# A change to a kernel

A Trainium2 kernel in raw Bass. Each change is traced through the code before it is run; then its result is given, and at the end why.

## The inputs

From the reference program:

~~~python
D_MODEL = 1024
BATCH = 1
SEQ = 256
DEPTH = 2
DEC_BATCH = 8
DEC_SEQ = 4
PAST_LEN = 2048
PAGE_SIZE = 128
GLA_HEADS = 4
GLA_DK = D_MODEL // 2
GLA_DV = D_MODEL
GLA_HDK = GLA_DK // GLA_HEADS
GLA_HDV = GLA_DV // GLA_HEADS
GLA_GATE_RANK = 16
GLA_TAU = 16.0
GLA_CHUNK = 64
GLA_SPLITS = [GLA_DK, 2 * GLA_DK, 2 * GLA_DK + GLA_DV, 2 * GLA_DK + 2 * GLA_DV]
GLA_IN = 2 * GLA_DK + 2 * GLA_DV + GLA_GATE_RANK
D_RNN = 1280
RG_BLOCKS = 8
RG_BLOCK = D_RNN // RG_BLOCKS
CONV_W = 4
RG_C = 8.0
PEER_HEADS = 8
PEER_NKEYS = 128
PEER_N = PEER_NKEYS * PEER_NKEYS
PEER_DQ = 256
PEER_DHALF = PEER_DQ // 2
PEER_TOPK = 16
PEER_TOKEN_BLOCK = 256
EPS = 1e-6
N_GLA = (DEPTH + 1) // 2
N_RG = DEPTH // 2
kernel_name = 'hybrid_gla_rglru_peer_step'
~~~

The reference program's inputs, by name, type and shape:

~~~text
x_prompt: float32 [1, 256, 1024]
x_sample: float32 [8, 4, 1024]
c_prompt: float32 [1, 1024]
c_sample: float32 [8, 1024]
state_gla: float32 [1, 8, 4, 128, 256]
state_rglru_h: float32 [1, 8, 1280]
state_rglru_conv: float32 [1, 8, 3, 1280]
ada_w: float32 [2, 1024, 6144]
ada_b: float32 [2, 6144]
norm_mix_g: float32 [2, 1024]
norm_ffn_g: float32 [2, 1024]
gla_w_in: float32 [1, 1024, 3088]
gla_w_gate2: float32 [1, 16, 512]
gla_b_gate: float32 [1, 512]
gla_onorm_g: float32 [1, 256]
gla_w_out: float32 [1, 1024, 1024]
rg_w_in: float32 [1, 1024, 2560]
rg_conv_w: float32 [1, 4, 1280]
rg_conv_b: float32 [1, 1280]
rg_w_a: float32 [1, 8, 160, 160]
rg_b_a: float32 [1, 1280]
rg_w_x: float32 [1, 8, 160, 160]
rg_b_x: float32 [1, 1280]
rg_lambda: float32 [1, 1280]
rg_w_out: float32 [1, 1280, 1024]
peer_w_q: float32 [2, 1024, 2048]
peer_sub_keys: float32 [2, 8, 2, 128, 128]
peer_u: float32 [2, 16384, 1024]
peer_v: float32 [2, 16384, 1024]
final_norm_g: float32 [1024]
~~~

## The kernel

This version passes the check below. Parts that the changes do not touch are left out, as marked.

~~~python
from contextlib import ExitStack
import concourse.bass as bass
from concourse import mybir
F32 = mybir.dt.float32
F32R = mybir.dt.float32r
U32 = mybir.dt.uint32
BF16 = mybir.dt.bfloat16
ALU = mybir.AluOpType
ACT = mybir.ActivationFunctionType
AX_X = mybir.AxisListType.X
P = 128
D = 1024
KD = D // P
SEQ = 256
NB, NT = 8, 4
T = SEQ + NB * NT
NSEQ = 1 + NB
EPS = 1e-6
HEADS, HDV = 4, 256
CH = 64
NCH = SEQ // CH
# ... lines 22 to 27 left out
GROUPS = SEQ // 2
LATE = GROUPS // 2
# ... lines 30 to 81 left out
MIX_ROW = {7: (2, 0), 9: (2, 1), 13: (3, 0), 15: (3, 1), 18: (4, 0), 19: (4, 1)}
# ... lines 83 to 107 left out
def build_step(nc, xt, ct, par, con, ada, gla_in, w_lr, w_gate2, gla_out, wq, keys, u_tab, u_rows, v_tab, rg_in, gates,
               rg_out, rg_tail, gla_state, h_state, conv_state,
               y_out, gla_p_out, gla_s_out, h_out, conv_p_out, conv_s_out):
    with ExitStack() as ctx:
        def sb(name, shape, dt=F32):
            return ctx.enter_context(nc.sbuf_tensor(name, shape, dt))
        def sem(name):
            return ctx.enter_context(nc.semaphore(name))
        hid_hi = sb("hid_hi", [P, KD, T], F32R)
        hid_lo = sb("hid_lo", [P, KD, T], F32R)
        raw = sb("raw", [P, RING, D])
        w_hi = sb("w_hi", [P, 2, D], F32R)
        w_lo = sb("w_lo", [P, 2, D], F32R)
# ... lines 121 to 124 left out
        mod = sb("mod", [P, 2, 6, KD, NSEQ])
        parm = sb("parm", [P, PAR_N])
        const = sb("const", [P, 2 * P])
        cond = sb("cond", [P, KD, NSEQ])
        coef = sb("coef", [P, KD, NSEQ])
# ... lines 130 to 133 left out
        def area(at, *dims, dt=F32, parts=P):
            n = 1
            for d in dims:
                n *= d
            v = arena[0:parts, at:at + n]
            if dt != F32:
                v = v.bitcast(dt)
            if len(dims) == 2:
                return v.rearrange("p (a b) -> p a b", a=dims[0])
            if len(dims) == 3:
                return v.rearrange("p (a b c) -> p a b c", a=dims[0], b=dims[1])
            return v
        acts = area(0, NKEY, SEQ)
        h_rep, mix_acc = area(32768, D), area(32768, D)
        picked = [area(33792 + D * b, D) for b in range(GRING)]
        v_rows = v_tab.rearrange("l i j d -> (l i j) d")
        x2 = area(0, KD, T)
# ... lines 151 to 176 left out
        q_own = area(6912, NB, P + NT)[:, :, 0:P].rearrange("p b (h t) -> p b h t", h=HEADS)[:, :, :, 0:NT]
# ... lines 178 to 187 left out
        mult = xb
# ... lines 189 to 193 left out
        tmp_s = area(20320, RT, NB, NT)
        hl_out = area(20640, RT, NSEQ)
# ... lines 196 to 203 left out
        pa_f = area(18816, SLOTS)
        pb_f = area(18944, SLOTS)
        pa = area(19072, SLOTS, dt=U32)
        pb = area(19200, SLOTS, dt=U32)
        slot = area(19328, 3, SLOTS)
        ssum = area(19712, 2, PH)
        scor = [area(19776, 16, NKEY), area(21824, 16, NKEY), area(23872, 4, NKEY)]
        cand = area(24384, PH, 256)
        val = area(26432, 16, TOPK)
        idx = area(26688, 16, TOPK, dt=U32)
        best = area(26944, PH, TOPK)
        slot_s = area(27072, 3, PICKS)
        pick_id, pick_w = sel_i[:, 0, SEQ:T].bitcast(U32), sel_i[:, 1, SEQ:T]
# ... lines 217 to 224 stand in the diff
        def ccol(name, parts=P):
            lo, hi = CON_COLS[name]
            return const[0:parts, lo:hi] if hi <= 2 * P else const_gla[0:parts, lo - 2 * P:hi - 2 * P]
        ident, iota = ccol("ident"), ccol("iota")
        pu = ctx.enter_context(nc.psum_tensor("pu", [P, 4, 512], F32))
        pm = ctx.enter_context(nc.psum_tensor("pm", [P, 4, 512], F32))
        raw_full = [sem(f"raw_full{s}") for s in range(RING)]
        hi_done = sem("hi_done")
        lo_done = sem("lo_done")
        split_used = sem("split_used")
        raw_used = sem("raw_used")
        gate_used = sem("gate_used")
        pu_evac = sem("pu_evac")
        x_ready = sem("x_ready")
        y_done = sem("y_done")
        inv_ready = sem("inv_ready")
        coef_ready = sem("coef_ready")
        smp_own = sem("smp_own")
        smp_ready = sem("smp_ready")
        smp_low = sem("smp_low")
        u_gelu = sem("u_gelu")
        u_prod = sem("u_prod")
        x_out = sem("x_out")
        x_back = sem("x_back")
# ... lines 249 to 254 stand in the diff
        hrep_done = sem("hrep_done")
        dot_ready = sem("dot_ready")
        dot_done = sem("dot_done")
        sgelu_ready = sem("sgelu_ready")
        swa_ready = sem("swa_ready")
        scaled_ready = sem("scaled_ready")
        mix_added = sem("mix_added")
        vec = sem("vec")
        act_own = sem("act_own")
        (consts_in, ones_set, cond_ready, side_in, sq_ready, sum_ready, mean_ready, root_ready, hid_ready, hh_ready,
         hl_ready) = [sem(n) for n in (
            "consts_in", "ones_set", "cond_ready", "side_in", "sq_ready", "sum_ready", "mean_ready", "root_ready",
            "hid_ready", "hh_ready", "hl_ready")]
        (lr_ready, lrt_ready, z_ready, absz_ready, minz_ready, log_ready, cum_ready, exps_ready, dend_ready,
         edend_ready, ke_ready, q_ready, qk_ready, tr_ready, tr_evac, sc_ready, sc_masked, qm_zero, qm_ready,
         kem_ready, os_ready, os_evac, o_ready, o_evac, ds_ready, s_new, st_in, st_used, stn_ready, st_out,
         omean_ready, oroot_ready, oinv_ready, osc_ready, otr_ready, og_ready, og_low, gla_p_done) = [sem(n) for n in (
# ... lines 272 to 276 left out
        (rg_side, conv_ready, tanh_ready, exp_a_ready, sqrt_ready, sp_ready, gelu_y, lame_ready, hs_ready, hg_ready) = [
            sem(n) for n in ("rg_side", "conv_ready", "tanh_ready", "exp_a_ready", "sqrt_ready", "sp_ready", "gelu_y",
                             "lame_ready", "hs_ready", "hg_ready")]
        (key_in, s_ready, s_evac, shift_ready, exp_ready, slot_ready, slot_t, sel_ready, oh_ready, oh_used,
         eq_ready, ob_act, ob_vec, abs_done, w_made, wh_ready, w_ready, lo_pool, ada_row_ready, ada_tr, mod_ready,
         out_ready, outs_done) = [sem(n) for n in (
# ... lines 283 to 288 left out
        TR = [("v0", 0, 2), ("v0", 1, 3), ("v0", 2, 0), ("v0", 3, 1), ("ke", 0, 2), ("kes", 0, 3), ("ke", 1, 0), ("ke", 2, 1),
# ... lines 290 to 292 left out
        O_BANK = [3, 2, 3, 2]
# ... lines 294 to 321 left out
        def _(sp_):
            for n, name in enumerate(order):
# ... lines 324 to 334 left out
                if name[:2] == "wq":
                    sp_.wait_ge(x_ready, KD + 2 * KD * int(name[2]))
# ... lines 337 to 345 left out
                elif name[:2] == "uv":
# ... lines 347 to 374 left out
                    sp_.dma_start(x2, x_keep).then_inc(x_back, 16)
# ... lines 376 to 386 left out
        def _(pool):
            def norm_samples(n, lay, j_shift):
# ... lines 389 to 400 left out
                pool.tensor_tensor(h_s, h_s, shift_s, ALU.add).then_inc(smp_ready, 1)
# ... lines 402 to 464 left out
            pool.memset(area(6912, NB * (P + NT)), 0.0).then_inc(qm_zero, 1)
# ... lines 466 to 505 left out
        def _(act):
            own = [0]
            def link(ins):
                own[0] += 1
                ins.then_inc(act_own, 1)
                act.wait_ge(act_own, own[0])
# ... lines 512 to 520 left out
            def ada_half(g, half, acc):
                if half == 0:
                    act.wait_ge(raw_used, KD * (g + 1))
                if g or half:
                    act.wait_ge(ada_tr, 2 * g + half)
                act.activation(ada_row[:], acc[:, half * P:half * P + P], ACT.Copy).then_inc(ada_row_ready, 1)
# ... lines 527 to 543 left out
            def high(s4, s2, full):
                act.wait_ge(raw_full[s4], full)
                act.activation(w_hi[:, s2, :], raw[:, s4, :], ACT.Copy).then_inc(hi_done, 1)
            def project(name, dest):
                total, m0, n0 = counts[name], SPLIT[name], STREAM[name]
                def group(i, first):
                    for s in range(2 if first else 0, 4):
                        act.wait_ge(split_used, i * 4 + (m0 + s - 1))
                        if not (first and s < 2):
                            act.activation(dest[:, i * 4 + (s - 2), :], pu[:, (s - 2) % 4, 0:T], ACT.Copy).then_inc(pu_evac, 1)
# ... lines 554 to 558 left out
                for s in range(2):
                    act.wait_ge(split_used, m0 + total - 1 + s)
                    act.activation(dest[:, total - 2 + s, :], pu[:, 2 + s, 0:T], ACT.Copy).then_inc(pu_evac, 1)
# ... lines 562 to 575 left out
            def square(n, kk):
                if n:
                    act.wait_ge(x_ready, (n - 1) * KD + kk + 1)
                act.activation(hid[:, kk, :], x[:, kk, :], ACT.Square).then_inc(sq_ready, 1)
            def norm_high(n, lay, j_shift):
                for kk in range(KD):
                    if kk == 2:
                        act.wait_ge(smp_ready, n + 1)
                        act.activation(hid_hi[:, :, SEQ:T], hid[:, :, SEQ:T], ACT.Copy).then_inc(hh_ready, 1)
                    act.wait_ge(hid_ready, n * KD + kk + 1)
                    if n == 0:
                        act.activation(hid_hi[:, kk, 0:SEQ], hid[:, kk, 0:SEQ], ACT.Copy).then_inc(hh_ready, 1)
                    else:
                        act.activation(hid_hi[:, kk, 0:SEQ], hid[:, kk, 0:SEQ], ACT.Identity,
                                       bias=mod[:, lay, j_shift, kk, 0:1]).then_inc(hh_ready, 1)
# ... lines 591 to 605 left out
            def peer(lay):
# ... lines 607 to 612 left out
                for n in range(9):
                    act.wait_ge(s_ready, lay * 9 + n + 1)
                    act.activation(scor[n // 4][:, 4 * (n % 4):4 * (n % 4) + 4, :],
                                   pm[:, n % 4, :].rearrange("p (a n) -> p a n", a=4), ACT.Copy).then_inc(s_evac, 1)
                act.wait_ge(hrep_ready, lay + 1)
                for half in range(2):
                    last = act.activation(h_rep[:, half * 512:half * 512 + 512], pm[:, 1 + half, :], ACT.Copy)
# ... lines 620 to 623 left out
                def gelu(tile, s):
                    act.activation(acts[:, bass.ds(tile, 1), :], pu[:, s % 4, 0:SEQ].unsqueeze(1),
                                   ACT.Gelu_apprx_tanh).then_inc(pu_evac, 1)
                def gelu_in_place(s):
                    act.activation(pu[:, s % 4, 0:SEQ], pu[:, s % 4, 0:SEQ], ACT.Gelu_apprx_tanh).then_inc(u_gelu, 1)
# ... lines 629 to 682 left out
                def weight_high(tile, s):
                    act.activation(hid_lo[:, s % 4, 0:SEQ].unsqueeze(1), acts[:, bass.ds(tile, 1), :], ACT.Copy).then_inc(wh_ready, 1)
                def v_step(c):
# ... lines 686 to 695 left out
                    if c == 2:
                        act.wait_ge(u_prod, (lay + 1) * LATE)
# ... lines 698 to 701 left out
                def sample_step(c):
                    for n in DOT_SUM_AT.get(c, ()):
                        act.wait_ge(dot_ready, lay * PICKS + n + 1)
                        act.activation(picked[n % GRING], picked[n % GRING], ACT.Copy,
# ... lines 706 to 709 left out
                    for n in MIX_SCALE_AT.get(c, ()):
# ... lines 711 to 713 left out
                        act.activation(src if n else mix_acc, src, ACT.Identity,
                                       scale=pick_wa[:, n:n + 1]).then_inc(scaled_ready, 1)
                if lay == 0:
# ... lines 717 to 720 left out
                    for n in range(LATE):
                        u_late_ada(n)
                else:
                    u_early(0, True)
                    for first, last, tt in ((1, 7, 0), (7, 10, 1), (10, 13, 2), (13, 16, None)):
                        with act.Fori(first, last) as i:
                            u_early(i, False)
                        if tt is not None:
                            softmax_exp(tt)
                    u_late(0, True)
                    with act.Fori(1, LATE // 4) as i:
                        u_late(i, False)
# ... lines 733 to 738 stand in the diff
            norm_root(0)
            ada_out(0, 2)
            for c in range(2):
                next_high(0, c)
            norm_high(0, 0, 0)
            def evac(n):
                act.wait_ge(tr_ready, n + 1)
                kind, c, bank = TR[n]
                rows, width = 64, 256 if kind == "kes" else 512
                dst = {"v0": lambda: v_tok[:, c, 0:512], "v1": lambda: v_tok[:, c, 512:1024], "ke": lambda: ke_tok[:, c, :],
                       "vs": lambda: v_s, "kes": lambda: ke_s}[kind]()
                act.activation(dst, pm[0:rows, bank, 0:width], ACT.Copy).then_inc(tr_evac, 1)
            def o_copy(c):
                act.wait_ge(o_ready, c + 1)
                act.activation(o_sq[c], pm[:, O_BANK[c], :], ACT.Square)
                act.activation(o_tok[c], pm[:, O_BANK[c], :], ACT.Copy).then_inc(o_evac, 1)
            def gate_step(j):
                if j == 5:
                    act.wait_ge(lr_ready, 1)
                    act.activation(lr_t, pm[0:RANK, 0, 0:T], ACT.Copy).then_inc(lrt_ready, 1)
# ... lines 759 to 776 left out
            def out_tile(t):
                act.wait_ge(split_used, SPLIT["gla_in"] + t + 1)
                act.activation(proj[:, t, :], pu[:, t % 2, 0:T], ACT.Copy if t < 16 else ACT.Silu).then_inc(pu_evac, 1)
            for j in range(24):
# ... lines 781 to 784 left out
                if j in MIX_ROW:
                    g, half = MIX_ROW[j]
                    ada_half(g, half, pu[:, ADA_BANK[g], :])
# ... lines 788 to 792 left out
                if j == 20:
# ... lines 794 to 796 left out
                    act.activation(o_sq[NCH], pu[:, 3, 0:HDV], ACT.Square)
                    act.activation(o_s, pu[:, 3, 0:HDV], ACT.Copy).then_inc(os_evac, 1)
# ... lines 799 to 801 left out
                if j == 22:
# ... lines 803 to 807 left out
                    for n in range(2 * NCH + 1):
                        part = o_s if n == 2 * NCH else o_tok[n // 2][:, n % 2 * HDV:n % 2 * HDV + HDV]
                        act.activation(part, part, ACT.Identity, scale=o_root[:, n:n + 1]).then_inc(osc_ready, 1)
# ... lines 811 to 816 left out
            for kk in range(KD):
                if kk == 3:
                    act.wait_ge(og_ready, KD + 2)
                    act.activation(hid_hi[:, :, SEQ:T], gt[:, :, SEQ:T], ACT.Copy).then_inc(hh_ready, 1)
                act.wait_ge(og_ready, OG_AT[kk] + 1)
                act.activation(hid_hi[:, kk, 0:SEQ], gt[:, kk, 0:SEQ], ACT.Copy).then_inc(hh_ready, 1)
# ... lines 823 to 841 left out
            for gate, (dst, bias) in enumerate(((g_r, "b_a"), (g_i, "b_x"))):
                for o in range(RT):
                    act.wait_ge(gate_used, gate * RT + o + 1)
                    act.activation(dst[:, o, :], pu[:, (gate * RT + o) % 4, 0:T], ACT.Sigmoid,
# ... lines 846 to 853 left out
            for s in (2, 3):
                act.wait_ge(split_used, m2 + s - 1)
                act.activation(rows[:, 14 + s, :], pu[:, s - 2, 0:T], ACT.Copy).then_inc(pu_evac, 1)
# ... lines 857 to 860 left out
            for s in (2, 3):
                act.wait_ge(split_used, m2 + s + 1)
                act.activation(rows[:, 16 + s, :], pu[:, s, 0:T], ACT.Copy).then_inc(pu_evac, 1)
# ... lines 864 to 869 left out
            act.activation(hid_hi[:], yb[:, 0:KD, :], ACT.Copy).then_inc(hh_ready, 1)
# ... lines 871 to 879 left out
        def _(pe):
            mm = pe.matmul
# ... lines 882 to 902 left out
            def ada_turn(g, half, turned):
                pe.wait_ge(ada_row_ready, 2 * g + half + 1)
                pe.transpose(turned[:, half * P:half * P + P], ada_row[:], ident).then_inc(ada_tr, 1)
# ... lines 906 to 914 left out
            def turn(g, half):
                ada_turn(g, half, pu[:, ADA_BANK[g], 2 * P:4 * P])
# ... lines 917 to 929 left out
            def project(name, norm=None):
# ... lines 931 to 936 left out
                def group(i, first):
                    for s in range(4):
# ... lines 939 to 941 left out
                        for kk in range(KD):
                            if first and s == 0 and norm is not None:
                                pe.wait_ge(hl_ready, LOW_BEFORE[name] + kk + 1)
                            last = three(pu[:, s, 0:T], slice(kk * P, kk * P + P), kk, hid_hi[:, kk, :], hid_lo[:, kk, :], s, KD)
# ... lines 946 to 949 left out
            def peer(lay):
# ... lines 951 to 953 left out
                for n in range(9):
                    if n >= 4:
                        pe.wait_ge(s_evac, lay * 9 + n - 3)
                    if n < 8:
                        for a in range(4):
                            hp = 4 * (n % 4) + a
                            last = mm(pm[:, n % 4, a * P:a * P + P], qp[:, hp, (n // 4) * P:(n // 4) * P + P], key[:, hp, :],
                                      start=True, stop=True)
                    else:
                        for hp in range(16):
                            at = hp // 4 * 32
                            last = mm(pm[at:at + 32, 0, (hp % 4) * P:(hp % 4) * P + P], qp[:, hp, SEQ:T], key[:, hp, :],
# ... lines 966 to 968 left out
                for kk in range(KD):
                    for g in range(4):
                        last = mm(pm[g * 32:g * 32 + 32, 1 + kk // 4, kk % 4 * P:kk % 4 * P + P], hid[:, kk, SEQ:T], ident,
# ... lines 972 to 975 left out
                def turn_slots(tt):
# ... lines 977 to 980 left out
                    for a in range(3):
                        last = pe.transpose(pm[:, tt, a * P:a * P + P], slot[:, a, :], ident)
                    last.then_inc(slot_t, 1)
                def u_high(s):
                    for kk in range(KD):
                        mm(pu[:, s, 0:SEQ], w_hi[:, s % 2, kk * P:kk * P + P], hid_hi[:, kk, 0:SEQ], start=(kk == 0), stop=False)
                        mm(pu[:, s, 0:SEQ], w_hi[:, s % 2, kk * P:kk * P + P], hid_lo[:, kk, 0:SEQ], start=False, stop=False)
                def u_low(s, s2):
                    for kk in range(KD):
                        last = mm(pu[:, s, 0:SEQ], w_lo[:, s2, kk * P:kk * P + P], hid_hi[:, kk, 0:SEQ], start=False,
# ... lines 991 to 1001 left out
                def u_late(i, s, first):
# ... lines 1003 to 1005 left out
                    else:
                        pe.wait_ge(u_prod, i * 4 + (lay * LATE + s - 3))
                    u_high(s % 4)
                    for r in range(2):
                        g = i * 8 + (g0 + 2 * s + r)
                        if r == 0:
                            pe.wait_ge(ob_vec, i * 4 + (lay * LATE + s + 1))
# ... lines 1013 to 1016 left out
                        for t in range(2):
                            mm(pm[:, 2 + r, t * P:t * P + P], oh_b[:, r, t, :], oh_hi[:, r, t, :], start=True, stop=False)
                            last = mm(pm[:, 2 + r, t * P:t * P + P], oh_b[:, r, t, :], oh_lo[:, r, t, :], start=False,
# ... lines 1020 to 1023 left out
                if lay == 0:
# ... lines 1025 to 1031 left out
                    for n in range(LATE):
                        ada_step(EARLY + n, pm[:, 0, :], pm[:, 1, :])
                        u_late(0, n, n < 4)
                else:
                    for first, last, tt in ((0, 7, 0), (7, 13, 1)):
                        with pe.Fori(first, last) as i:
                            for s in range(4):
                                u_early(i, s)
                        turn_slots(tt)
                    for c in range(52, EARLY):
                        u_early(c // 4, c % 4, c < POOL_LOWS)
                    for s in range(4):
                        u_late(0, s, True)
                    with pe.Fori(1, LATE // 4) as i:
                        for s in range(4):
                            u_late(i, s, False)
                def v_four(i, first=False, final=False):
                    for s in range(4):
# ... lines 1050 to 1073 stand in the diff
            pe.wait_ge(cond_ready, 1)
            for bank in range(4):
                mm(pu[:, bank, 0:2 * P], ones, const[:], start=True, stop=True)
            ada_sums("ada_a", 0)
            pe.wait_ge(mod_ready, 2)
            def turns(n):
                kind, c, bank = TR[n]
                if n >= 4:
                    pe.wait_ge(tr_evac, TR_AFTER[n])
                at = slice(c * CH, c * CH + CH)
                if kind in ("v0", "v1"):
                    for a in range(4):
                        last = pe.transpose(pm[0:CH, bank, a * P:a * P + P], vt[:, (kind == "v1") * 4 + a, at], ident)
                elif kind == "ke":
                    for a in range(4):
                        last = pe.transpose(pm[0:CH, bank, a * P:a * P + P], k_end[:, a, at], ident)
                else:
                    for h in range(HEADS):
                        rows = slice(h // 2 * 32, h // 2 * 32 + 32)
                        for e in range(2 if kind == "vs" else 1):
                            col = (h % 2 * 2 + e) * P if kind == "vs" else h % 2 * P
                            src = vt[:, 2 * h + e, SEQ:T] if kind == "vs" else k_end[:, h, SEQ:T]
                            last = mm(pm[rows, bank, col:col + P], src, ident, start=True, stop=True)
                last.then_inc(tr_ready, 1)
            def chunk_out(c):
                bank = O_BANK[c]
                for p in range(2):
                    for hh in range(2):
                        h = 2 * p + hh
                        last = mm(pm[hh * CH:hh * CH + CH, bank, p * HDV:p * HDV + HDV], sc[:, c * HEADS + h, :],
                                  v_tok[:, c, h * HDV:h * HDV + HDV], start=(p == 0), stop=(c == 0), skip_group_check=True)
                if c:
                    pe.wait_ge(s_new, HEADS * c)
                    for p in range(2):
                        for hh in range(2):
                            h = 2 * p + hh
                            last = mm(pm[hh * CH:hh * CH + CH, bank, p * HDV:p * HDV + HDV], q[:, h, c * CH:c * CH + CH],
                                      s_pr[:, h, :], start=False, stop=True, skip_group_check=True)
                last.then_inc(o_ready, 1)
            def chunk_state(c):
                for h in range(HEADS):
                    last = mm(pm[:, h // 2, (h % 2) * HDV:(h % 2 + 1) * HDV], ke_tok[:, c, h * P:h * P + P],
                              v_tok[:, c, h * HDV:(h + 1) * HDV], start=True, stop=True)
                last.then_inc(ds_ready, 1)
            def sample_out():
                for h in range(HEADS):
                    mm(pu[h * 32:h * 32 + 32, 3, 0:HDV], sc_s[:, h, :], v_s[:, h % 2 * HDV:h % 2 * HDV + HDV],
                       start=True, stop=False, skip_group_check=True)
                for b in range(NB):
                    for h in range(HEADS):
                        last = mm(pu[h * 32:h * 32 + 32, 3, 0:HDV], q_m[:, b, h * 32:h * 32 + 32],
                                  s_in[:, b, h * HDV:h * HDV + HDV], start=False, stop=(b == NB - 1), skip_group_check=True)
                last.then_inc(os_ready, 1)
            def sample_state(b, banks):
                pe.wait_ge(kem_ready, b + 1)
                for hh in range(2):
                    for p in range(2):
                        last = mm(banks[:, p, hh * HDV:hh * HDV + HDV], ke_m[b][p * 32:p * 32 + 32, hh * P:hh * P + P],
                                  v_s[p * 32:p * 32 + 32, hh * HDV:hh * HDV + HDV], start=True, stop=True)
                last.then_inc(st_used, 1)
            def gla_piece(j):
                if j == 3:
                    pe.wait_ge(side_in, 32)
                    for kk in range(KD):
                        last = mm(pm[0:RANK, 0, 0:T], lr_w[:, kk, :], hid[:, kk, :], start=(kk == 0), stop=(kk == KD - 1))
                    last.then_inc(lr_ready, 1)
                if j == 4:
                    pe.wait_ge(lrt_ready, 1)
                    for h in range(HEADS):
                        last = mm(pm[:, h, 0:T], gate2[:, h * P:h * P + P], lr_t, start=True, stop=True)
# ... lines 1144 to 1157 left out
                if j == 15:
                    pe.wait_ge(qk_ready, 1)
                    pe.wait_ge(tr_evac, 8)
                    for c in range(NCH):
                        for h in range(HEADS):
                            mm(pm[0:CH, c // 2, ((c % 2) * 4 + h) * CH:((c % 2) * 4 + h + 1) * CH],
                               k[:, h, c * CH:(c + 1) * CH], q[:, h, c * CH:(c + 1) * CH], start=True, stop=True)
                    for h in range(HEADS):
                        rows = slice(h // 2 * 32, h // 2 * 32 + 32)
                        last = mm(pm[rows, 2, h % 2 * 32:h % 2 * 32 + 32], k[:, h, SEQ:T], q[:, h, SEQ:T], start=True, stop=True)
# ... lines 1168 to 1194 left out
                if j == 21:
# ... lines 1196 to 1199 left out
                    sample_state(4, pu[:, 2:4, :])
                if j == 22:
                    pe.wait_ge(stn_ready, HEADS * 5)
                    for n, (p, e) in enumerate(((0, 0), (0, 1), (1, 0), (1, 1))):
                        pe.wait_ge(osc_ready, 2 * NCH - 1 + p)
                        for c in range(NCH):
                            last = pe.transpose(o_turned[n][:, c * P:c * P + P], o_tok[c][:, p * HDV + e * P:p * HDV + e * P + P],
                                                ident)
# ... lines 1208 to 1234 left out
            for c in range(KD):
                pe.wait_ge(lo_done, LOWS["gla_out"] + c + 1)
                if c >= 4:
                    pe.wait_ge(x_ready, c - 3)
# ... lines 1239 to 1260 left out
            for c in range(8):
                gate, sg, part = c // 4, c // 2 % 2, c % 2
# ... lines 1263 to 1274 left out
            for c in range(4):
                pe.wait_ge(lo_done, LOWS["rg_in2"] + c + 1)
                pe.wait_ge(pu_evac, BANKED["rg_in2"] + c - 3)
                chunk(pu[:, c, 0:T], c % 2).then_inc(split_used, 1)
# ... lines 1279 to 1281 left out
            for o in range(KD):
# ... lines 1283 to 1285 left out
                else:
                    pe.wait_ge(x_ready, 2 * KD + o - 3)
# ... lines 1288 to 1302 left out
        def _(dve):
            own = [0]
            tt_, ts, stt = dve.tensor_tensor, dve.tensor_scalar, dve.scalar_tensor_tensor
            def link(ins):
                own[0] += 1
                ins.then_inc(vec, 1)
                dve.wait_ge(vec, own[0])
            def bc(v, *shape):
                for axis in range(len(v.shape), len(shape)):
                    v = v.unsqueeze(axis)
                return v.to_broadcast(list(shape))
            def samples(v):
                return v[:, :, SEQ:T].rearrange("p k (b t) -> p k b t", b=NB)
            def low(m, s4, s2, l2=None):
                dve.wait_ge(hi_done, m + 1)
                tt_(w_lo[:, s2 if l2 is None else l2, :], raw[:, s4, :], w_hi[:, s2, :].bitcast(F32), ALU.subtract).then_inc(lo_done, 1)
# ... lines 1319 to 1327 left out
            def moving_low(src, name):
                dve.wait_ge(hh_ready, HIGH_BEFORE[name] + 1)
                tt_(hid_lo[:], src, hid_hi[:].bitcast(F32), ALU.subtract).then_inc(hl_ready, 1)
            def norm_inverse(n):
                dve.wait_ge(sum_ready, n + 1)
                ts(mean, pm[:, 0, 0:T], 1.0 / D, EPS, ALU.mult, ALU.add).then_inc(mean_ready, 1)
# ... lines 1334 to 1337 left out
                stt(root, newt, 1.5, root, ALU.add, ALU.mult).then_inc(inv_ready, 1)
# ... lines 1339 to 1343 left out
            def norm_apply(n, lay, j_shift):
# ... lines 1345 to 1359 left out
                for kk in range(KD):
                    if n == 0:
                        ts(hid[:, kk, 0:SEQ], hid[:, kk, 0:SEQ], shift(kk), None, ALU.add).then_inc(hid_ready, 1)
# ... lines 1363 to 1372 left out
            def residual(kk, mixed, x_in, lay, j_gate):
                stt(x[:, kk, 0:SEQ], mixed[:, 0:SEQ], mod[:, lay, j_gate, kk, 0:1], x_in[:, kk, 0:SEQ], ALU.mult, ALU.add)
                part = newt[:, kk * 32:kk * 32 + 32]
                link(tt_(part.rearrange("p (b t) -> p b t", b=NB), mixed[:, SEQ:T].rearrange("p (b t) -> p b t", b=NB),
                         bc(mod[:, lay, j_gate, kk, 1:NSEQ], P, NB, NT), ALU.mult))
                tt_(x[:, kk, SEQ:T], x_in[:, kk, SEQ:T], part, ALU.add).then_inc(x_ready, 1)
            def state_sample(b, banks):
                dve.wait_ge(os_ready, 1)
                dve.wait_ge(st_used, b + 1)
                for h in range(HEADS):
                    s_v, end = s_in[:, b, h * HDV:(h + 1) * HDV], SEQ + b * NT + NT - 1
                    stt(s_v, s_v, e_pos[:, h, end:end + 1], banks[:, h // 2, h % 2 * HDV:h % 2 * HDV + HDV], ALU.mult,
                        ALU.add).then_inc(stn_ready, 1)
# ... lines 1386 to 1409 left out
            def mods(first, last):
                for g in range(first, last):
# ... lines 1412 to 1414 left out
                    tt_(mod[:, g // 6, g % 6].rearrange(by_half, half=2), turned[:, :, :, 0:NSEQ],
                        bc(pcol("ada_b", g * KD, g * KD + KD), P, KD, NSEQ).rearrange(by_half, half=2),
                        ALU.add).then_inc(mod_ready, 1)
            def route(lay, tt):
# ... lines 1419 to 1441 left out
                for which, src in enumerate((pa_f, pb_f)):
                    link(tt_(onek[:, 0:slots_n], bc(src[:, 0:slots_n], P, slots_n, TOPK), place, ALU.is_equal))
# ... lines 1444 to 1446 left out
                    link(dve.tensor_reduce(sl[:, which, :], onek[:, 0:slots_n], AX_X, ALU.add))
                dve.wait_ge(exp_ready, lay * 3 + tt + 1)
                link(dve.tensor_reduce(ssum[:, 0, 0:heads_n], by_head, AX_X, ALU.add))
                link(dve.reciprocal(ssum[:, 1, 0:heads_n], ssum[:, 0, 0:heads_n]))
                last = tt_(by_head, by_head, bc(ssum[:, 1, 0:heads_n], P, heads_n, TOPK), ALU.mult)
# ... lines 1452 to 1455 left out
            def peer(lay):
# ... lines 1457 to 1463 left out
                m0, n0, u0, g0, l0 = SPLIT[name], lay * NKEY, BANKED[name], lay * GROUPS, lay * LATE
                link(ts(pa_f[:, 0:PICKS], slot_s[:, 0, :], float(NKEY), float(lay * NKEY * NKEY), ALU.mult, ALU.add))
                link(tt_(pa_f[:, 0:PICKS], pa_f[:, 0:PICKS], slot_s[:, 1, :], ALU.add))
# ... lines 1467 to 1489 left out
                def product(tile, s):
                    one = acts[:, bass.ds(tile, 1), :]
                    tt_(one, one, pu[:, s % 4, 0:SEQ].unsqueeze(1), ALU.mult).then_inc(u_prod, 1)
                def u_late(i, s, slot, first=False, final=False):
# ... lines 1494 to 1503 left out
                    for r in range(2):
# ... lines 1505 to 1509 left out
                        elif r == 0:
                            dve.wait_ge(u_prod, i * 4 + (l0 + s))
                        times_g(i, 2 * s + r, r)
                def weight_low(tile, n, s):
                    dve.wait_ge(wh_ready, n + 1)
                    tt_(hid_lo[:, 4 + s % 4, 0:SEQ].unsqueeze(1), acts[:, bass.ds(tile, 1), :],
                        hid_lo[:, s % 4, 0:SEQ].bitcast(F32).unsqueeze(1), ALU.subtract).then_inc(w_ready, 1)
# ... lines 1517 to 1521 left out
                def sample_step(c):
# ... lines 1523 to 1528 left out
                    if c == SPROD_AT:
                        link(dve.tensor_reduce(sum4, ident.rearrange("p (g t) -> p t g", g=4), AX_X, ALU.add))
                        dve.wait_ge(sgelu_ready, lay + 1)
                        tt_(pick_wa, pick_g, pick_w, ALU.mult).then_inc(swa_ready, 1)
                    for n in MIX_ADD_AT.get(c, ()):
                        if n:
# ... lines 1535 to 1537 left out
                            tt_(mix_acc, mix_acc, picked[(PICKS + n) % GRING], ALU.add).then_inc(mix_added, 1)
# ... lines 1539 to 1545 left out
                if lay == 0:
                    for n in range(LATE):
                        u_late(0, n, u_load(0, EARLY + n)[0], first=(n == 0), final=(n == LATE - 1))
                else:
                    for s in range(4):
                        u_late(0, s, s, first=(s == 0))
                    with dve.Fori(1, LATE // 4 - 1) as i:
                        for s in range(4):
                            u_late(i, s, s)
                    for s in range(4):
                        u_late(LATE // 4 - 1, s, s, final=(s == 3))
                low(m0 + NKEY, 0, 0)
                weight_low(0, n0, 0)
                dve.wait_ge(w_made, g0 + GROUPS)
                dve.wait_ge(u_gelu, l0 + LATE)
                product(NKEY - 1, 3)
                for c in range(NKEY):
                    v_step(c)
                    sample_step(c)
# ... lines 1565 to 1576 stand in the diff
            dve.wait_ge(mod_ready, 2)
            norm_coef(0, pcol("mix_g", 0, KD), 0, 0)
            for c in range(2):
                next_low(0, c)
            norm_apply(0, 0, 0)
            def state_chunk(c):
                dve.wait_ge(ds_ready, c + 1)
                if c:
                    dve.wait_ge(o_ready, c + 1)
                    dve.wait_ge(s_new, HEADS * c)
                for h in range(HEADS):
                    add, end = pm[:, h // 2, (h % 2) * HDV:(h % 2 + 1) * HDV], c * CH + CH - 1
                    if c == 0:
                        dve.tensor_copy(s_pr[:, h, :], add).then_inc(s_new, 1)
                    else:
                        stt(s_pr[:, h, :], s_pr[:, h, :], e_pos[:, h, end:end + 1], add, ALU.mult, ALU.add).then_inc(s_new, 1)
            def out_sums(c):
                if c < NCH:
                    dve.wait_ge(o_evac, c + 1)
                    return dve.tensor_reduce(o_sum[:, 2 * c:2 * c + 2], o_sq[c].rearrange("p (a d) -> p a d", a=2), AX_X, ALU.add)
                dve.wait_ge(os_evac, 1)
                return dve.tensor_reduce(o_sum[:, 2 * c:2 * c + 1], o_sq[c].unsqueeze(1), AX_X, ALU.add)
            def gla_step(j):
                if j == 3:
                    dve.memset(sc_s, 0.0)
                if j == 7:
                    dve.wait_ge(absz_ready, 1)
                    for h in range(HEADS):
                        last = ts(decay[:, h, :], pm[:, h, 0:T], pcol("b_gate", h, h + 1), 0.0, ALU.add, ALU.min)
# ... lines 1606 to 1610 left out
                if j == 10:
                    for h in range(HEADS):
                        last = dve.tensor_tensor_scan(decay[:, h, :], ccol("keep"), decay[:, h, :], 0.0, ALU.mult, ALU.add)
                    last.then_inc(cum_ready, 1)
                if j == 11:
                    dve.wait_ge(cum_ready, 1)
                    for h in range(HEADS):
# ... lines 1618 to 1621 left out
                        last = tt_(k_end[:, h, SEQ:T].rearrange("p (b t) -> p b t", b=NB),
                                   s4[:, :, NT - 1:NT].to_broadcast([P, NB, NT]), s4, ALU.subtract)
                    last.then_inc(dend_ready, 1)
                if j == 12:
                    dve.wait_ge(exps_ready, 1)
                    dve.wait_ge(pu_evac, 8)
                    stt(q, q, float(P) ** -0.5, e_pos, ALU.mult, ALU.mult).then_inc(q_ready, 1)
# ... lines 1629 to 1635 left out
                if j == 17:
# ... lines 1637 to 1640 left out
                    for p in range(2):
                        rows = slice(p * 32, p * 32 + 32)
# ... lines 1643 to 1651 left out
                if j == 22:
                    out_sums(NCH)
                    link(out_sums(3))
                    ts(o_mean, o_sum, 1.0 / HDV, EPS, ALU.mult, ALU.add).then_inc(omean_ready, 1)
# ... lines 1656 to 1658 left out
                    link(stt(o_tmp, o_tmp, -0.5, o_mean, ALU.mult, ALU.mult))
                    stt(o_root, o_tmp, 1.5, o_root, ALU.add, ALU.mult).then_inc(oinv_ready, 1)
                if j == 23:
                    state_sample(3, pm[:, 0:2, :])
                    state_sample(4, pu[:, 2:4, :])
# ... lines 1664 to 1668 left out
            def gated(kk):
# ... lines 1670 to 1674 left out
                stt(tile, turned, pcol("onorm_g", e, e + 1), tile, ALU.mult, ALU.mult).then_inc(og_ready, 1)
# ... lines 1676 to 1682 left out
            for e in range(2):
                turned = pm[:, 0, e * P:e * P + P].rearrange("p (h t) -> p h t", h=HEADS)
                tile = gt.rearrange("p (h e) t -> p h e t", e=2)[:, :, e, SEQ:T]
                stt(tile, turned, pcol("onorm_g", e, e + 1), tile, ALU.mult, ALU.mult).then_inc(og_ready, 1)
            hh0 = HIGH_BEFORE["gla_out"]
            for kk in range(KD):
                if kk == 1:
                    dve.wait_ge(hh_ready, hh0 + 4)
                    tt_(hid_lo[:, :, SEQ:T], gt[:, :, SEQ:T], hid_hi[:, :, SEQ:T].bitcast(F32), ALU.subtract).then_inc(og_low, 1)
                dve.wait_ge(hh_ready, hh0 + kk + (1 if kk < 3 else 2))
                tt_(hid_lo[:, kk, 0:SEQ], gt[:, kk, 0:SEQ], hid_hi[:, kk, 0:SEQ].bitcast(F32), ALU.subtract).then_inc(hl_ready, 1)
# ... lines 1694 to 1703 left out
            def conv_tile(o):
                dve.wait_ge(pu_evac, BANKED["rg_in"] + o + 1)
                link(ts(xc[:, o, :], xb[:, o, :], cw[:, 3 * RT + o:3 * RT + o + 1], pcol("conv_b", o, o + 1),
                        ALU.mult, ALU.add))
                for tap in range(3):
                    back = 3 - tap
                    link(stt(xc[:, o, back:SEQ], xb[:, o, 0:SEQ - back], cw[:, tap * RT + o:tap * RT + o + 1],
# ... lines 1711 to 1753 left out
            dve.tensor_copy(hl_out[:, :, 1:NSEQ], samples(g_r)[:, :, :, NT - 1]).then_inc(hs_ready, 1)
# ... lines 1755 to 1763 left out
            for kk in range(KD):
                stt(hid[:, kk, :], x[:, kk, :], pcol("final_g", kk, kk + 1), root, ALU.mult, ALU.mult).then_inc(out_ready, 1)
# ... lines 1766 to 1769 left out
def kernel(**inputs):
# ... lines 1771 to 1775 left out
        kk, n = a.shape[0] // P, a.shape[1] // P
        return a.reshape(kk, P, n, P).transpose(2, 1, 0, 3).reshape(n, P, kk * P)
    def cols(a):
# ... lines 1779 to 1789 left out
    for name, v in (("ident", np.eye(P)), ("iota", np.tile(np.arange(P), (P, 1))), ("keep", np.tile(keep, (P, 1))),
                    ("causal", np.triu(np.ones((CH, CH)))),
                    ("sample_causal", np.tile(np.triu(np.ones((32, 32))) * (seq_of[:, None] == seq_of[None]), (2, 1))),
                    ("seq_mask", np.tile(seq_of[:, None] == np.arange(NB)[None], (2, 1)))):
# ... lines 1794 to 1845 left out
~~~

## The check

Each version is built for the chip and then run in the instruction-level simulator with its race detector on. The run must end, and the outputs must be finite and agree with the reference within bounds. A version can fail by a data race, a semaphore race, a deadlock, NaN or inf, wrong values, a read of memory that it has not written, or a refusal by the build. The simulator fills memory that was never written with NaN and refuses most reads of bytes that still belong to an earlier tile.

## Change 1, to the kernel above

~~~diff
--- before.py
+++ after.py
@@ -217,8 +217,9 @@
         pick_u, pick_g, pick_wa, sum4 = [ada_row[:, n * PICKS:n * PICKS + PICKS] for n in range(4)]
         oh_b = w_lo[:, 0, 0:512].rearrange("p (g t n) -> p g t n", g=2, t=2)
         oh_hi = w_lo[:, 0, 512:1024].rearrange("p (g t n) -> p g t n", g=2, t=2)
-        def v_out(kk):
-            return (pm, pu)[kk // 4][:, kk % 4, 0:T]
+        def v_turned(kk):
+            return pu[:, kk // 2, kk % 2 * SEQ:kk % 2 * SEQ + SEQ]
+        v_tok_out = area(4096, 4, 512)
         def pcol(name, a=0, b=None):
             lo, hi = PAR_COLS[name]
             return parm[:, lo + a:hi if b is None else lo + b]
@@ -249,6 +250,11 @@
         preset = sem("preset")
         o_turned = [pm[:, 2, :], pm[:, 3, :], pu[:, 2, :], pu[:, 3, :]]
         v_bank = sem("v_bank")
+        v_evac_act = sem("v_evac_act")
+        v_evac_vec = sem("v_evac_vec")
+        v_turn = sem("v_turn")
+        s_mix = sem("s_mix")
+        xs_ready = sem("xs_ready")
         picked_in = [sem(f"picked_in{b}") for b in range(GRING)]
         ids_ready = sem("ids_ready")
         hrep_ready = sem("hrep_ready")
@@ -733,6 +739,9 @@
                 for c in range(NKEY):
                     v_step(c)
                     sample_step(c)
+                for half in range(2):
+                    act.wait_ge(v_bank, lay * 3 + 2 * half + 1)
+                    act.activation(v_tok_out[:, 2 * half, :], pm[:, 2 * half, :], ACT.Copy).then_inc(v_evac_act, 1)
             for kk in range(KD):
                 square(0, kk)
             root_table()
@@ -1050,24 +1059,33 @@
                         pe.wait_ge(lo_done, i * 4 + (l0 + NKEY - POOL_LOWS + s + 1))
                         pe.wait_ge(w_ready, i * 4 + (n0 + s + 1))
                         start, stop = first and s == 0, final and s == 3
-                        for kk in range(KD):
-                            if start and kk >= 4:
-                                pe.wait_ge(u_prod, (lay + 1) * LATE + kk - KD + 1)
-                            out, cols = v_out(kk)[:, 0:SEQ], slice(kk * P, kk * P + P)
-                            mm(out, w_hi[:, s % 2, cols], hid_lo[:, s, 0:SEQ], start=start, stop=False)
-                            mm(out, w_hi[:, s % 2, cols], hid_lo[:, 4 + s, 0:SEQ], start=False, stop=False)
-                            last = mm(out, w_lo[:, s % 2, cols], hid_lo[:, s, 0:SEQ], start=False, stop=stop)
-                            if stop and kk < KD - 1:
+                        for bank in range(4):
+                            out, cols = pm[:, bank, :], slice(bank // 2 * 512, bank // 2 * 512 + 512)
+                            tok = slice(bank % 2 * P, bank % 2 * P + P)
+                            mm(out, hid_lo[:, s, tok], w_hi[:, s % 2, cols], start=start, stop=False)
+                            mm(out, hid_lo[:, 4 + s, tok], w_hi[:, s % 2, cols], start=False, stop=False)
+                            last = mm(out, hid_lo[:, s, tok], w_lo[:, s % 2, cols], start=False, stop=stop)
+                            if stop and bank < 3:
                                 last.then_inc(v_bank, 1)
                         last.then_inc(split_used, 1)
                 v_four(0, first=True)
                 with pe.Fori(1, NKEY // 4 - 1) as i:
                     v_four(i)
                 pe.wait_ge(mix_added, (lay + 1) * (PICKS - 1))
+                pe.wait_ge(u_prod, (lay + 1) * LATE)
                 for kk in range(KD):
-                    mm(v_out(kk)[:, SEQ:T], mix_acc[:, kk * P:kk * P + P], sum4, start=False, stop=True,
-                       skip_group_check=True)
+                    last = mm(pu[:, 3, kk * 32:kk * 32 + 32], mix_acc[:, kk * P:kk * P + P], sum4, start=True, stop=True)
+                last.then_inc(s_mix, 1)
                 v_four(NKEY // 4 - 1, final=True)
+                pe.wait_ge(xs_ready, lay + 1)
+                for half in range(2):
+                    pe.wait_ge(v_evac_act, 2 * lay + half + 1)
+                    pe.wait_ge(v_evac_vec, 2 * lay + half + 1)
+                    for a in range(4):
+                        for tb in range(2):
+                            last = pe.transpose(v_turned(half * 4 + a)[:, tb * P:tb * P + P],
+                                                v_tok_out[:, half * 2 + tb, a * P:a * P + P], ident)
+                        last.then_inc(v_turn, 1)
             pe.wait_ge(ones_set, 1)
             for kk in range(KD):
                 square_sum(0, kk)
@@ -1565,12 +1583,22 @@
                 dve.wait_ge(x_back, 16 * (lay + 1))
                 if lay == 0:
                     dve.wait_ge(mod_ready, 12)
-                for kk in range(KD):
-                    if kk < KD - 1:
-                        dve.wait_ge(v_bank, lay * (KD - 1) + kk + 1)
+                dve.wait_ge(s_mix, lay + 1)
+                by_seq = "p k (b t) -> p k b t"
+                part = area(33792, KD, NB * NT)
+                link(tt_(part.rearrange(by_seq, b=NB), pu[:, 3, 0:256].rearrange("p (k b t) -> p k b t", k=KD, b=NB),
+                         bc(mod[:, lay, 5, :, 1:NSEQ], P, KD, NB, NT), ALU.mult))
+                tt_(x[:, :, SEQ:T], x2[:, :, SEQ:T], part, ALU.add).then_inc(xs_ready, 1)
+                for half in range(2):
+                    if half == 0:
+                        dve.wait_ge(v_bank, lay * 3 + 2)
                     else:
                         dve.wait_ge(split_used, m0 + 2 * NKEY)
-                    residual(kk, v_out(kk), x2, lay, 5)
+                    dve.tensor_copy(v_tok_out[:, 2 * half + 1, :], pm[:, 2 * half + 1, :]).then_inc(v_evac_vec, 1)
+                for kk in range(KD):
+                    dve.wait_ge(v_turn, lay * KD + kk + 1)
+                    stt(x[:, kk, 0:SEQ], v_turned(kk), mod[:, lay, 5, kk, 0:1], x2[:, kk, 0:SEQ], ALU.mult,
+                        ALU.add).then_inc(x_ready, 1)
             dve.wait_ge(consts_in, 80)
             norm_inverse(0)
             mods(0, 2)
~~~

### Trace

1. The diff, hunk by hunk.
 - Names: `v_out` goes. `v_turned(kk)` is `pu[:, kk // 2, kk % 2 * SEQ ...]`, two 256-column halves per `pu` bank. `v_tok_out = area(4096, 4, 512)` covers arena columns 4096 to 6143.
 - Semaphores: `v_evac_act`, `v_evac_vec`, `v_turn`, `s_mix` and `xs_ready` are added.
 - ScalarE: after the v loop it copies `pm` banks 0 and 2 to `v_tok_out`.
 - TensorE: `v_four` swaps its operands and writes `pm` banks 0 to 3 in full. The sample product moves to `pu[:, 3, 0:256]`. Sixteen transposes fill `pu` banks 0 to 3.
 - VectorE: a sample residual, copies of `pm` banks 1 and 3, then eight `stt` reads of `v_turned(kk)`.

2. Arena space. `acts` is 128 × 256, so columns 0 to 32767, and `v_tok_out` lies on tiles 16 to 23. `x2` is 8 × 288 = 2304 columns, ending below 4096, so the two stay apart. Could an evacuation overwrite weights still being read? ScalarE waits for `v_bank`, which only the final `v_four` raises, after its last `w_ready` wait. `weight_low` of tiles 16 to 23 came earlier on VectorE, and each followed its `wh_ready`. The copies are behind both readers of those tiles.

3. Algebra and shapes. `mm(out, hid_lo[:, s, tok], w_hi[:, s % 2, cols])` gives tokens on partitions and 512 model columns, 2 KiB, exactly one bank. Stationary is 128 × 128, both operands F32R. Bank 0 holds tokens 0 to 127 with columns 0 to 511; bank 1 holds tokens 128 to 255 with the same columns; banks 2 and 3 hold columns 512 to 1023. The transpose reads `v_tok_out[:, half * 2 + tb, a * P ...]` and writes token block `tb` of `v_turned(half * 4 + a)`. For kk = 5, half = 1 and a = 1: columns 640 to 767, as required. The mapping is right.

4. Accumulation. First trip: start at s = 0 once per bank. Middle trips: neither flag. Last trip: stop at s = 3. Each bank holds a single group, so no second start clears its written-bits. The transposes and the sample products into `pu` do not accumulate over earlier data.

5. Counts for layer 0. The final trip raises `v_bank` to 1, 2, 3 for banks 0, 1, 2, and bank 3 raises `split_used`. ScalarE waits for 1 and then 3, which cover banks 0 and 2. VectorE waits for 2 (bank 1), and for `m0 + 2 * NKEY` (bank 3). Layer 1 adds 3 to each, matching `lay * 3`. `v_evac_act` and `v_evac_vec` rise by 2 per layer, `v_turn` by 8, `s_mix` and `xs_ready` by 1. All agree.

6. Could the sample product hit an unread `pu[:, 3]`? The new `pe.wait_ge(u_prod, (lay + 1) * LATE)` covers every product read, and `product(NKEY - 1, 3)` stands before VectorE's v loop, so it cannot deadlock. `mix_added` covers `mix_acc`. The old waits for kk >= 4 guarded `pu`, which the new v matmuls no longer write, so removing them loses nothing.

7. Does VectorE reach `s_mix` safely? TensorE raises it before the final `v_four`, and that trip still depends only on earlier VectorE steps. `part = area(33792, KD, 32)` lies on `picked[0]`, whose adds VectorE made itself before `mix_added` completed. The multiply goes through `link`, so the add reads finished data. `x[:, :, SEQ:T]` is published by `xs_ready`; TensorE waits for it before transposing and `v_turn` precedes each `x_ready`, so later readers of `x` are ordered. The same wait protects `pu` bank 3 from its transposes.

8. Transposed banks. Which accesses share a bank? `v_turned(0)` is `pu[:, 0, 0:256]` and `v_turned(1)` is `pu[:, 0, 256:512]`; likewise 2 and 3, 4 and 5, 6 and 7. TensorE does `last.then_inc(v_turn, 1)` after each a, with both `tb` blocks done. VectorE does `dve.wait_ge(v_turn, lay * KD + kk + 1)` and then reads `v_turned(kk)`.

9. Hand run for kk = 0. `v_turn` becomes 1 once the two transposes of kk = 0 are done. VectorE may then read all 128 partitions of `pu` bank 0, columns 0 to 255. TensorE goes straight on to a = 1 and writes bank 0, columns 256 to 511, over the same partitions, with no wait between. Does another line order the pair? `pe.wait_ge(v_evac_act ...)` and `v_evac_vec` are taken once per half, before a = 0. `x_ready`, raised by the read, is not waited for here. Nothing orders them.

10. Could timing alone keep VectorE away? In half 0 it may still be copying `pm` bank 3. In half 1 it cannot be kept away: `v_evac_vec` at 2 means that both copies are finished, so VectorE is free for its `v_turn` waits. After `v_turn` 5 the `stt` of kk = 4 may read bank 2 while TensorE transposes kk = 5 into bank 2. kk = 6 with kk = 7 repeats it in bank 3. The columns are disjoint, but the Trainium skill's PSUM page says that two different engines in one bank and one 32-partition quadrant collide even at disjoint columns, and requires guarding by bank and quadrant.

11. How the untouched code treats banks: the removed `v_out` gave each kk its own bank; `gated` takes `o_turned[n]` banks; and VectorE waits for `absz_ready` before its `pm[:, h]` reads. These fit a whole-bank discipline, though the last wait's producer is left out. The start of `v_four` on `pm` columns 256 to 511 depends in part on omitted `ada` lines and is left open.

12. Weighing. Values, counts and progress come out sound in the printed lines. The one fault is the unordered TensorE write and VectorE read in one `pu` bank, four times per layer. It is open in the ordering whatever the schedule, with real overlap likely in half 1. The forecast is a PSUM bank conflict reported as a data race; the remaining doubt is whether the detector compares banks or only bytes.

Verdict before the run: it fails with a data race (chance of passing: 17 in 100).

### Result

The version failed with a data race.

~~~text
PsumBankConflict: PSUM bank conflict (core 0): DVE READ(pu) and the earlier PE WRITE(pu) both use PSUM bank 0, partitions 0-31, and nothing orders them: the earlier instruction is PE instruction #7020 and engine DVE is only synchronized with PE instructions through #7018.
Prior Instruction I-12598 :  PE Matmult out=[dt.float32@pu_set+384:[[2048, 128], [1, 128]]] in=[dt.float32@const_set:[[256, 128], [1, 128]], dt.float32@arena_set+4736:[[36864, 128], [1, 128]]] start_tensor_calc=True stop_tensor_calc=True is_transpose=True tile_size=(128, 128) tile_position=(0, 0)  update:S[v_turn]++1
Current Instruction I-17415 : DVE TensorScalarPtr wait:S[v_turn]>=1 out=[dt.float32@arena_set+34560:[[36864, 128], [1, 256]]] in=[dt.float32@pu_set:[[2048, 128], [1, 256]], dt.float32@mod_set+360:[[864, 128], [1, 1]], dt.float32@arena_set:[[36864, 128], [1, 256]]] op0=AluOpType.mult reverse0=False op1=AluOpType.add reverse1=False apply_transpose=False is_tensor_scalar_addr=False is_scalar_tensor_tensor=True is_tensor_tensor_scan=False negate_second_output=False  update:S[x_ready]++1
~~~

## Trying a fix

Steps 8 to 10 found this fault. PE #7020, at `pu_set+384`, is the second transpose of kk = 1; #7018 ends kk = 0 and raised `v_turn` to 1, which releases the bank 0 read. One count per bank, after its odd kk, is needed.

~~~diff
--- before.py
+++ after.py
@@ -1086,5 +1086,6 @@
                             last = pe.transpose(v_turned(half * 4 + a)[:, tb * P:tb * P + P],
                                                 v_tok_out[:, half * 2 + tb, a * P:a * P + P], ident)
-                        last.then_inc(v_turn, 1)
+                        if a % 2:
+                            last.then_inc(v_turn, 1)
             pe.wait_ge(ones_set, 1)
             for kk in range(KD):
@@ -1597,5 +1598,5 @@
                     dve.tensor_copy(v_tok_out[:, 2 * half + 1, :], pm[:, 2 * half + 1, :]).then_inc(v_evac_vec, 1)
                 for kk in range(KD):
-                    dve.wait_ge(v_turn, lay * KD + kk + 1)
+                    dve.wait_ge(v_turn, lay * (KD // 2) + kk // 2 + 1)
                     stt(x[:, kk, 0:SEQ], v_turned(kk), mod[:, lay, 5, kk, 0:1], x2[:, kk, 0:SEQ], ALU.mult,
                         ALU.add).then_inc(x_ready, 1)
~~~

Each layer now raises `v_turn` four times, once per finished `pu` bank, and the waits ask for 1, 1, 2, 2, 3, 3, 4, 4, then 5 to 8 in layer 1. TensorE writes no further `pu` bank within these transposes after releasing it, so all four pairs close. Neither wait feeds back into the transposes, so no deadlock arises. The remaining risk is a second ordering fault in left-out lines, which the first stop may have hidden. Chance of passing: 85 in 100.

The patched version passed the check.

The run confirms that one `v_turn` count per filled `pu` bank satisfies the check; the patched version was not run on a chip. The patch cures the fault: each read now follows all four transposes into its bank. Where the try says that TensorE writes "no further `pu` bank", only the released bank is meant: TensorE does go on to write the next banks. It gives up the overlap of an even kk's read with the next kk's transposes. The rest of the change stays, and the printed lines show no other place to mend.

## Why change 1 failed

The deciding rule is on the Trainium skill's PSUM page: two engines must be ordered by bank and 32-partition quadrant, whatever the columns. Before the change, `v_out(kk)` gave every kk its own bank, so a count per kk was also a count per bank.

A chip would be harmed whenever the two accesses overlap in time: the page reports `PSUM_COLLISION`, status 1004 and wrong reads.

The trace in hindsight. The forecast was right, and steps 8 and 9 decided it. Step 10 overstates the timing: when `v_evac_vec` is 2, VectorE still has the `stt` reads of kk = 0 to 3 before that of kk = 4, so the printed lines do not show that it "cannot be kept away" in half 1, nor that overlap is likely there, as step 12 says. The counts of step 5 hold. Step 11 says itself that the `pm` hand-over and the producer of `absz_ready` rest on left-out lines; neither carried the finding. The result settles step 12's doubt: for two different engines in PSUM, as here, the checker compares banks and partitions, not bytes. Its report names a pair in half 0 and rests on the missing order. The patched version passed, so no second fault that the check detects lay behind this one.

To carry over. When a change packs two separately signalled results into one PSUM bank, check that the write of the second and the other engine's read of the first are ordered, whichever comes first: the writer may wait for the read, or, as in the patch, the read may wait for the write. Disjoint columns in the same bank and quadrant do not separate them.
